# A change to a kernel

A Trainium2 kernel in raw Bass. Each change is traced through the code before it is run; then its result is given, and at the end why.

## The inputs

From the reference program:

~~~python
D_MODEL = 1024
BATCH = 1
SEQ = 2048
DEPTH = 1
GRID_W = 64
CTX_LEN = 256
DN_HEADS = 4
DN_HEAD_DIM = 128
DN_WIDTH = DN_HEADS * DN_HEAD_DIM
DN_CHUNK = 64
DN_CONV_W = 3
HY_WIDTH = 256
HY_BANDS = 16
HY_EMB = 1 + 2 * HY_BANDS
HY_ORDER = 64
HY_CONV_W = 3
HY_TARGET = 1e-2
HY_FAST = 0.3
HY_SLOW = 1.5
SC_WIDTH = 256
SC_CONV_W = 3
N_BRANCH = 3
A_COLS = 4 * DN_WIDTH + 4 * DN_HEADS
B_OFF = A_COLS
C_OFF = B_OFF + 3 * HY_WIDTH
G_OFF = C_OFF + 3 * SC_WIDTH
N_IN = G_OFF + N_BRANCH * D_MODEL
N_EXPERTS = 16
CAPACITY_FACTOR = 2
EXPERT_FF = 768
NORM_EPS = 1e-6
kernel_name = "hybrid_deltanet_hyena_shortconv_ecmoe_diffusion"
~~~

The reference program's inputs, by name, type and shape:

~~~text
x: float32 [1, 2048, 1024]
c: float32 [1, 1024]
ctx: float32 [1, 256, 1024]
c_ctx: float32 [1024]
ada_w: float32 [1, 1024, 6144]
ada_b: float32 [1, 6144]
norm1_g: float32 [1, 1024]
norm2_g: float32 [1, 1024]
w_in: float32 [1, 1024, 6672]
dn_conv_w: float32 [1, 3, 1536]
dn_a_log: float32 [1, 2, 4]
dn_dt_bias: float32 [1, 2, 4]
dn_norm_g: float32 [1, 128]
hy_conv_w: float32 [1, 3, 768]
hy_conv_b: float32 [1, 768]
hy_w1: float32 [1, 33, 64]
hy_b1: float32 [1, 64]
hy_w2: float32 [1, 64, 64]
hy_b2: float32 [1, 64]
hy_w3: float32 [1, 64, 512]
hy_freq: float32 [1, 64]
hy_d_bias: float32 [1, 256]
sc_conv_w: float32 [1, 3, 256]
w_branch_a: float32 [1, 512, 1024]
w_branch_b: float32 [1, 256, 1024]
w_branch_c: float32 [1, 256, 1024]
w_out: float32 [1, 1024, 1024]
router_w: float32 [1, 1024, 16]
exp_w_gate: float32 [1, 16, 1024, 768]
exp_w_up: float32 [1, 16, 1024, 768]
exp_w_down: float32 [1, 16, 768, 1024]
final_norm_g: float32 [1024]
~~~

## The kernel

This version passes the check below. Parts that the changes do not touch are left out, as marked.

~~~python
import math
from contextlib import ExitStack
import numpy as np
import concourse.bass as bass
from concourse import mybir
F32 = mybir.dt.float32
U32 = mybir.dt.uint32
ALU = mybir.AluOpType
ACT = mybir.ActivationFunctionType
AXX = mybir.AxisListType.X
ds = bass.ds
P = 128
# ... lines 13 to 19 left out
HEADS, HD = 4, 128
# ... lines 21 to 27 left out
STEPS = (CTX + SEQ) // P
# ... lines 29 to 38 left out
BLK = 16 * P + 16
# ... lines 40 to 44 left out
def shape_tables():
# ... lines 46 to 48 left out
    tri = np.stack([ui, li, su, sl], 1).astype(np.float32)
# ... lines 50 to 72 left out
    inv = top([gr, -gi], [gi, gr])
# ... lines 74 to 101 left out
def build(nc, A, out, stop=99):
    scr = lambda name, shape: nc.dram_tensor(name, shape, F32).ap()
# ... lines 104 to 106 left out
    nc_d, ti_d = scr("nc_d", (STEPS, 32 * BLK)), scr("ti_d", (4, 64 * BLK))
# ... lines 108 to 115 left out
    with ExitStack() as top:
        used = []
        def sem(name):
            used.append(nc.alloc_semaphore(name))
            return used[-1]
# ... lines 121 to 124 left out
        def sbt(stack, name, shape, dt=F32):
            return stack.enter_context(nc.sbuf_tensor(name, shape, dt))
        PS = [top.enter_context(nc.psum_tensor(f"bank{i}", [P, 512], F32)) for i in range(8)]
        settled = top.enter_context(nc.semaphore("settled"))
        def plainly(eng):
            eng.sem_inc(settled, 1)
# ... lines 131 to 148 left out
        with ExitStack() as st:
# ... lines 150 to 173 left out
            with nc.Block() as block:
# ... lines 175 to 216 left out
                def _(act):
# ... lines 218 to 256 left out
                    def to_hT(g):
                        tiles, off, s = groups[g]
# ... lines 259 to 290 left out
                def _(dve):
# ... lines 292 to 354 left out
                    def to_hT(g):
                        tiles, off, s = groups[g]
# ... lines 357 to 441 left out
        off = sbt(gst, "off", [P, 2, P])
        tri = sbt(gst, "tri", [P, 4, P])
        UI, LI, SU, SL = range(4)
        quads = [(tp, hp, kind) for tp in range(2) for hp in range(2) for kind in range(4)]
        NQ = len(quads)
        with_ctx = lambda Q: quads[Q][0] == 0 and quads[Q][2] < 3
        units, first = [], []
        for Q, (tp, hp, kind) in enumerate(quads):
# ... lines 450 to 453 left out
        NG = len(units)
# ... lines 455 to 459 left out
        turned_units = [g for g, u in enumerate(units) if u[1] in (1, 2)]
        conv_units = [g for g, u in enumerate(units) if u[1] < 3]
        norm_no = {g: q for q, g in enumerate(normed_units)}
        turn_no = {g: r for r, g in enumerate(turned_units)}
# ... lines 464 to 466 left out
        late_units = {}
        with ExitStack() as st:
            TB, YB, SB, NTB, RW = 3, 7, 4, 3, 3
# ... lines 470 to 475 left out
            yb = sbt(st, "yb", [P, YB, TW])
            s2 = sbt(st, "s2", [P, SB, TW])
            nat = sbt(st, "nat", [P, NTB, TW])
# ... lines 479 to 488 left out
            raw_in = [raw_in0] + [sem(f"raw_in{k}_d") for k in range(1, RW)]
            p1_mm, p5_mm, u2_mm, y_mm, u3_mm, z_mm, c21_mm, cx_mm = [sem(n + "_d") for n in ("p1_mm", "p5_mm", "u2_mm", "y_mm", "u3_mm", "z_mm", "c21_mm", "cx_mm")]
# ... lines 491 to 496 stand in the diff
            yb_st, nat_st = [sem(f"yb_st{b}") for b in range(YB)], [sem(f"nat_st{b}") for b in range(NTB)]
            X, Y, Z = lambda Q: PS[Q % 2], PS[2], PS[3]
# ... lines 499 to 504 left out
            def source(g):
                Q, i = quad_of[g], g - first[quad_of[g]]
# ... lines 507 to 509 left out
            def released(eng, g):
                if units[g][1] < 3:
                    eng.wait_ge(conv3, conv_no[g] + 1)
                else:
                    eng.wait_ge(conv1, g + 1)
# ... lines 515 to 519 left out
            def yb_stored(g):
                return 16 * sum(len(places(v)) for v in range(g % YB, g + 1, YB) if units[v][1] != 2)
            def nat_stored(r):
                return 16 * sum(len(places(turned_units[v])) for v in range(r % NTB, r + 1, NTB))
# ... lines 524 to 527 left out
            with ExitStack():
                @block.sync
                def _(sp):
# ... lines 531 to 534 left out
                    def store(g):
# ... lines 536 to 542 left out
                        if kind != 2:
                            dst = (qT_d, kT_d, None, sz_d)[kind]
                            for c in places(g):
                                sp.dma_start(dst[c:c + chunks, :, h, :].rearrange("c p t -> p c t"),
                                             yb[:, g % YB, 0:w].rearrange("p (c t) -> p c t", t=P)).then_inc(yb_st[g % YB], 16)
                        if kind in (1, 2):
# ... lines 549 to 551 left out
                            for c in places(g):
                                sp.dma_start(dst[c:c + chunks, :, h, :].rearrange("c p t -> p c t"),
                                             nat[:, r % NTB, 0:w].rearrange("p (c t) -> p c t", t=P)).then_inc(nat_st[r % NTB], 16)
# ... lines 555 to 557 left out
                    sp.dma_start(tri[:, :, :], A["t_tri"]).then_inc(gw_in, 16)
                    for r in range(4):
                        sp.dma_start(ti_d[r].rearrange("(p c) -> p c", p=P), A["t_zero"]).then_inc(img_ok, 16)
                    for Q in range(1, RW):
# ... lines 562 to 568 stand in the diff
                            sp.wait_ge(sums_ok, 9)
                            sp.dma_start(cr_d.rearrange("i r t -> r i t"), crs[:, :, :]).then_inc(img_ok, 16)
                        if Q + RW < NQ:
                            sp.wait_ge(c21_mm, Q + 1)
# ... lines 573 to 583 stand in the diff
                    def product(bank, lhs, rhs, first):
                        for k in range(4):
                            mm = pe.matmul(bank[:, :], lhs[:, k, :], rhs[:, k, :], start=first and k == 0, stop=k == 3, skip_group_check=not first)
                        return mm
                    def gate_rows(n):
                        off, w = gate_groups[n]
# ... lines 590 to 593 left out
                        for k in range(KD):
                            last = pe.matmul(PS[6 + n % 2][0:16, 0:w], wg[:, k, :], h_of(k, off, w), start=(k == 0), stop=(k == KD - 1))
                        last.then_inc(rows_mm, 1)
                    def gate_turn(n):
                        off, w = gate_groups[n]
                        pe.wait_ge(rows_cp, n + 1)
                        for j in range(w // P):
                            c = off // P + j
                            last = pe.transpose(PS[5][:, c * 16:(c + 1) * 16], gT[0:16, n % 2, j * P:(j + 1) * P], eye[0:16, 0:16])
                        last.then_inc(gates_tr, 1)
                    def gate_sums():
# ... lines 605 to 609 left out
                        for i, m in enumerate((UI, LI, SL, SU, None, None)):
# ... lines 611 to 653 left out
                    for Q in range(NQ):
# ... lines 655 to 677 left out
                        pe.wait_ge(p1s_ok, Q + 1)
# ... lines 679 to 711 left out
                        product(X(Q), w(Q, 1, 1), T4, False).then_inc(c21_mm, 1)
# ... lines 713 to 719 left out
                def _(act):
# ... lines 721 to 753 left out
                    def centre(g):
# ... lines 755 to 757 left out
                        if i < 4:
                            act.wait_ge((c11_ok, c22_ok, c12_ok, c21_mm)[i], Q + 1)
# ... lines 760 to 777 left out
                    def square(g):
# ... lines 779 to 782 left out
                        act.activation(s2[:, q % SB, 0:w], yb[:, g % YB, 0:w], ACT.Square).then_inc(sq_ok, 1)
# ... lines 784 to 789 left out
                    def to_nat(g):
                        r, w = turn_no[g], width(units[g][2])
                        act.wait_ge(tr_mm, r + 1)
                        if r >= NTB:
                            act.wait_ge(nat_st[r % NTB], nat_stored(r - NTB))
                        act.activation(nat[:, r % NTB, 0:w], PS[6 + r % 2][:, 0:w], ACT.Copy).then_inc(nat_ok, 1)
# ... lines 796 to 807 left out
                    def gate_rows(n):
                        off, w = gate_groups[n]
# ... lines 810 to 813 left out
                    for Q in range(NQ):
                        late = in_turn(Q)
                        kept(p1s, X(Q), p1_mm, c11_ok, p1s_ok, Q)
# ... lines 817 to 835 left out
                        behind([first[Q]])
                        if Q == 0:
                            gate_rows(4)
                        behind([first[Q] + 1])
                        if with_ctx(Q):
                            context(Q)
# ... lines 842 to 848 stand in the diff
                        else:
                            pool.wait_ge(conv1, g + 1)
# ... lines 851 to 856 stand in the diff
                        dve.wait_ge(raw_in[Q % RW], 16 * (Q // RW + 1))
                        if Q >= 1:
                            dve.wait_ge(p5_mm, Q)
# ... lines 860 to 887 left out
                    def token4(p):
                        dve.wait_ge(t2_ok, p + 1)
                        if p:
                            dve.wait_ge(c21_mm, NQ // 2)
# ... lines 892 to 912 left out
                    def silu(g):
# ... lines 914 to 916 left out
                        if v >= 0 and units[v][1] != 2:
                            dve.wait_ge(yb_st[v % YB], yb_stored(v))
                        if v in turn_no:
                            dve.wait_ge(tr_mm, turn_no[v] + 1)
                        dve.tensor_tensor(yb[:, g % YB, 0:w], tmp[:, g % TB, 0:w], sg[:, g % TB, 0:w], ALU.mult).then_inc(y_ok, 1)
                    def normed(g):
# ... lines 923 to 925 left out
                        dve.scalar_tensor_tensor(yb[:, g % YB, 0:w], yb[:, g % YB, 0:w], scale, s2[:, q % SB, 0:w],
                                                 ALU.mult, ALU.mult).then_inc(yn_ok, 1)
                    def behind(slots):
                        for s in slots:
                            if s in conv_no:
                                conv(s)
                            if 1 <= s <= NG:
# ... lines 933 to 941 left out
                    def gate_inputs():
# ... lines 943 to 945 left out
                        link(dve.tensor_scalar_max(beta[:, :, :], gl[:, :, 0:8], CLAMP))
                        dve.wait_ge(gw_in, 48)
# ... lines 948 to 953 stand in the diff
                        link(dve.tensor_scalar_add(gt[:, :, :], ge[:, :, :], 2.0))
                        link(dve.reciprocal(gt[:, :, :], gt[:, :, :]))
# ... lines 956 to 1004 left out
                    late_units["dve"] = lambda: behind(range(first[NQ - 1] + 2, NG + 4))
# ... lines 1006 to 1012 left out
        with ExitStack() as st:
            NL = len(LEVELS)
            AHEAD, DEEP = 4, 5
# ... lines 1016 to 1021 left out
            CR, R, S, O, TTF = big("CR", 2), big("R", 2), big("S", 2), sbt(st, "O", [P, 2, 2, HEADS, P]), big("TTF", 2)
            kT, qT, kN, vN, T = [sbt(st, n, [P, 2, 2, HEADS, P]) for n in ("kT", "qT", "kN", "vN", "T")]
            V = big("V", 2)
            E1, Tq, TTm = [sbt(st, n, [P, HEADS, P]) for n in ("E1", "Tq", "TTm")]
            Tb = sbt(st, "Tb", [P, 2, 2, 256])
            negc = sbt(st, "negc", [P, NCH, 8])
            shared = gm[:, :, :].rearrange("p k c -> p (k c)")
            nb = [shared[:, r * 256:(r + 1) * 256] for r in range(2)]
            raw_u = [shared[64:128, 512 + r * 256:512 + (r + 1) * 256] for r in range(2)]
            prod, unit = sbt(st, "prod", [P, 64]), shared[:, 1024:1280]
# ... lines 1032 to 1038 stand in the diff
            TR_mm, v_ok, upd_mm, out_mm, sx_ok, s_ok, o_ok = sem("TR_mm"), sem("v_ok"), sem("upd_mm"), sem("out_mm"), sem("sx_ok"), sem("s_ok"), sem("o_ok")
            heads = range(HEADS)
            b4 = lambda bank: PS[bank][:, :].rearrange("p (h c) -> p h c", c=P)
            mask4 = lambda m: m.unsqueeze(1).to_broadcast([P, HEADS, P])
            def mixed(v, b, h, n, first):
                at = v[:, first, h, :]
                step = (1 - 2 * first) * HEADS * P + b
# ... lines 1046 to 1052 left out
            cum_rows = lambda f, d: attn(f, d) if f < 2 else R[:, d] if f == 3 else CR[:, d]
            cum_sem = lambda f: cr_in[f // 2 if f < AHEAD else f % 2]
            cum_loads = lambda f: 64 if f < AHEAD else 64 + 32 * ((f - AHEAD) // 2 + 1)
            HALF = 8
            ROWS = 16
            INV = 3 + 2 * (ROWS - 2) + 1
            grid = lambda v: v.rearrange("q (i c) -> q i c", c=ROWS)
            turned_grid = lambda v: v.rearrange("q (c i) -> q i c", c=ROWS)
            def solve(eng, b, half):
                x, t, n = nb[b % 2], Tb[:, b % 2, 0, :], [b * INV + (0 if half == 0 else 3 + 2 * (HALF - 1))]
                def link(ins):
                    n[0] += 1
                    ins.then_inc(inv, 1)
                    eng.wait_ge(inv, n[0])
                if half == 0:
                    if b >= 1:
                        eng.wait_ge(inv, n[0])
                    eng.wait_ge(nb_in[b % 2], 64 * (b // 2 + 1))
                    if b == 0:
                        eng.wait_ge(lv_in, 32)
                    if b >= 2:
                        for w in range(2):
                            eng.wait_ge(tb_st[w], 32 * (b - 1))
                    link(eng.tensor_copy(t, unit))
                    link(eng.tensor_copy(grid(x[64:128, :]), turned_grid(raw_u[b % 2])))
                    link(eng.tensor_scalar(grid(t)[:, 1:ROWS, 0], x[:, 1:ROWS], -1.0, None, ALU.mult))
                for k in (range(1, HALF) if half == 0 else range(HALF, ROWS - 1)):
                    area = [P, ROWS - 1 - k, k + 1]
                    work = prod[:, 0:(ROWS - 1 - k) * (k + 1)].rearrange("q (i c) -> q i c", c=k + 1)
                    link(eng.tensor_tensor(work, x[:, k * ROWS + k + 1:(k + 1) * ROWS].unsqueeze(2).to_broadcast(area), grid(t)[:, k:k + 1, 0:k + 1].to_broadcast(area), ALU.mult))
                    link(eng.tensor_tensor(grid(t)[:, k + 1:ROWS, 0:k + 1], grid(t)[:, k + 1:ROWS, 0:k + 1], work, ALU.subtract))
                if half == 1:
                    link(eng.tensor_copy(grid(Tb[64:128, b % 2, 1, :]), turned_grid(t[64:128, :])))
# ... lines 1086 to 1088 left out
                return ((0, 4, 5, 2, 3), (0, 4, 5, 2, 3), (0, 0, 1, 6, 7), (0, 4, 5, 6, 7))[f][what]
            with ExitStack():
                @block.sync
# ... lines 1092 to 1106 stand in the diff
                    def load_sums(f):
                        for d in range(2):
                            if f >= AHEAD:
                                sp.wait_ge(Em_ok, nth(0 if f == AHEAD else f - 1, d))
                            sp.dma_start(cum_rows(f, d), sums_of(f, d).rearrange("h t -> (h t)").unsqueeze(0).to_broadcast([P, HEADS * P])).then_inc(cum_sem(f), 16)
# ... lines 1112 to 1123 left out
                    def store_gram(f):
                        sp.wait_ge(nc_ok, f + 1)
                        sp.dma_start(nc_d[f].rearrange("(h r) -> h r", r=8 * BLK)[:, 0:P * P].rearrange("h (s c) -> s h c", c=P), Nc[:, f % AHEAD]).then_inc(nc_st[f % 2], 16)
                    def load_blocks(b):
                        for w in range(2):
                            f = 2 * b + w
                            sp.wait_ge(nc_st[w], 16 * (b + 1))
                            if b >= 2:
                                sp.wait_ge(inv, (b - 1) * INV)
                            sp.dma_start(nb[b % 2][32 * w:32 * w + 32, :].rearrange("q (i c) -> q i c", c=ROWS), padded(nc_d[f])[:, :, 0:ROWS]).then_inc(nb_in[b % 2], 16)
                            sp.dma_start(raw_u[b % 2][32 * w:32 * w + 32, :].rearrange("q (i c) -> q i c", c=ROWS), padded(nc_d[f])[:, :, 0:ROWS]).then_inc(nb_in[b % 2], 16)
                    def store_blocks(b):
                        sp.wait_ge(inv, (b + 1) * INV)
                        for w in range(2):
                            m = 2 * b + w
                            if m >= 4:
                                sp.wait_ge(t_in[w], 16 * (b - 1))
                            for d in range(2):
                                sp.dma_start(padded(ti_d[m % 4, d * 32 * BLK:(d + 1) * 32 * BLK])[:, :, 0:ROWS],
                                             Tb[64 * d + 32 * w:64 * d + 32 * w + 32, b % 2, d].rearrange("q (i c) -> q i c", c=ROWS)).then_inc(tb_st[w], 16)
                    def load_inverse(m):
                        sp.wait_ge(tb_st[m % 2], 32 * (m // 2 + 1))
                        if m >= 2:
                            sp.wait_ge(F_tr, m - 1)
                        sp.dma_start(T[:, m % 2].rearrange("p d h t -> p (d h) t"),
                                     ti_d[m % 4].rearrange("(e r) -> e r", r=8 * BLK)[:, 0:P * P].rearrange("e (c t) -> c e t", t=P)).then_inc(t_in[m % 2], 16)
# ... lines 1150 to 1152 left out
                            sp.dma_start(chunked(o_d[d], s, d), O[:, s % 2, d]).then_inc(o_st[s % 2], 16)
                    unit_store = late_units["store"]
                    sp.wait_ge(img_ok, 80)
# ... lines 1156 to 1164 stand in the diff
                    load_sums(3)
                    store_gram(0)
# ... lines 1167 to 1181 stand in the diff
                    load_sums(4)
                    load_front(4)
                    for s in range(STEPS):
# ... lines 1185 to 1189 left out
                        if s % 2 and s + 2 < STEPS:
                            load_inverse(s + 2)
                        if s + AHEAD + 1 < STEPS:
                            load_sums(s + AHEAD + 1)
                            load_front(s + AHEAD + 1)
# ... lines 1195 to 1198 left out
                        if s % 2 == 0 and s + 2 < STEPS:
                            store_blocks((s + 2) // 2)
                            load_inverse(s + 2)
# ... lines 1202 to 1213 left out
                def _(pe):
# ... lines 1215 to 1218 left out
                    def key_product(f, d):
# ... lines 1220 to 1222 left out
                        elif f == 2:
                            pe.wait_ge(conv1, NG)
                            pe.wait_ge(conv3, len(conv_units))
                        elif f < AHEAD:
                            pe.wait_ge(n_ok, nth(f // 2, d))
                        elif d == 0:
                            pe.wait_ge(at_ok, nth(f - 1, 1))
                        else:
                            pe.wait_ge(n_ok, nth(f, 0))
                        mm4(front_bank(f, 1 + d), kF[:, f % 2, d], kF[:, f % 2, d]).then_inc(kk_mm, 1)
                    def query_product(f, d):
                        if f == 0:
                            pe.wait_ge((c11_ok, c12_ok)[d], NQ)
                        elif f == 2:
                            pe.wait_ge(nat_ok, len(turned_units))
                        elif f < AHEAD:
                            pe.wait_ge(at_ok, nth(f - 1, d))
                        elif d == 0:
                            pe.wait_ge(n_ok, nth(f, 1))
                        else:
                            pe.wait_ge(at_ok, nth(f, 0))
                        mm4(front_bank(f, 3 + d), kF[:, f % 2, d], qF[:, f % 2, d]).then_inc(kq_mm, 1)
                    def merge_inner(m, l):
                        v, b = T[:, m % 2], LEVELS[l]
                        if l == 0:
                            pe.wait_ge(t_in[m % 2], 16 * (m // 2 + 1))
                            pe.wait_ge(nc_ok, m + 1)
# ... lines 1250 to 1301 left out
                    pe.wait_ge(nc_ok, AHEAD - 1)
                    merge_inner(0, 0)
                    merge_outer(0, 0)
                    pe.wait_ge(at_ok, nth(AHEAD - 1, 1))
# ... lines 1306 to 1350 left out
                def _(act):
                    def decay(f, d):
                        act.wait_ge(cm_ok, nth(f, d))
# ... lines 1354 to 1363 left out
                    def other_halves(m, l):
                        b = LEVELS[l]
                        if l == 0:
                            act.wait_ge(t_in[m % 2], 16 * (m // 2 + 1))
                        else:
                            act.wait_ge(up_ok, level(m, l - 1))
                        act.activation(Tq[:, :, :].rearrange("p h (n t b) -> p (h n) t b", t=2, b=b), mixed(T[:, m % 2], b, 0, HEADS, 1), ACT.Copy).then_inc(Tq_ok, 1)
# ... lines 1371 to 1386 left out
                            decay(f, d)
                    late_units["act"]()
# ... lines 1389 to 1394 stand in the diff
                    for s in range(STEPS):
                        f, m = s + AHEAD, s + 1
# ... lines 1397 to 1410 left out
                                turned(m, l)
                @block.gpsimd
# ... lines 1413 to 1419 stand in the diff
                        for d in range(2):
                            pool.wait_ge(ldv[s % 2], 64 * (s // 2 + 1))
                            pool.tensor_tensor(kN[:, s % 2, d], kN[:, s % 2, d], per_token(erest, s, d), ALU.mult).then_inc(kd_ok, 1)
# ... lines 1423 to 1429 stand in the diff
                    pool.wait_ge(inv, INV)
                    decayed_keys(0)
                    for d in range(2):
                        masked(AHEAD, d)
                    solve(pool, 1, 0)
                    for s in range(STEPS):
# ... lines 1436 to 1438 left out
                        if s % 2 == 0 and s + 2 < STEPS:
                            solve(pool, (s + 2) // 2, 1)
                        if f + 1 < STEPS:
                            for d in range(2):
                                masked(f + 1, d)
                        if s + 1 < STEPS:
                            decayed_keys(s + 1)
                        if s % 2 and f < STEPS:
# ... lines 1447 to 1456 stand in the diff
                        if d and f >= 1:
                            dve.wait_ge(nc_ok, f)
# ... lines 1459 to 1461 left out
                        last.then_inc(n_ok, 1)
                    def gram_sum(f):
                        dve.wait_ge(n_ok, nth(f, 1))
                        dve.tensor_tensor(Nc[:, f % AHEAD], Nc[:, f % AHEAD], N2[:, :, :], ALU.add).then_inc(nc_ok, 1)
                    def attention(f, d):
                        dve.wait_ge(kq_mm, nth(f, d))
                        dve.tensor_tensor(attn(f, d), attn(f, d), b4(front_bank(f, 3 + d)), ALU.mult).then_inc(at_ok, 1)
                    def rest(s, d):
                        dve.wait_ge(k_mm, nth(s, d))
                        dve.wait_ge(ldv[s % 2], 64 * (s // 2 + 1))
                        if s == 0 and d == 0:
                            dve.wait_ge(neg_ok, 2)
# ... lines 1474 to 1484 left out
                    def crossed(m, l):
                        dve.wait_ge(P_mm, level(m, l))
                        dve.tensor_tensor(E1[:, :, :], b4(0), mask4(lv[:, l, :]), ALU.mult).then_inc(P_ok, 1)
                    def joined(m, l):
                        b = LEVELS[l]
                        dve.wait_ge(U_mm, level(m, l))
                        t = mixed(T[:, m % 2], b, 0, HEADS, 0)
                        dve.tensor_tensor(t, t, PS[2][:, :].rearrange("p (n t b) -> p n t b", t=2, b=b), ALU.subtract).then_inc(up_ok, 1)
                    def front(f):
                        for d in range(2):
                            gram(f, d)
# ... lines 1496 to 1505 stand in the diff
                        gram_sum(f)
                    for f in range(2):
                        for d in range(2):
# ... lines 1509 to 1519 stand in the diff
                        crossed(0, l)
                        joined(0, l)
# ... lines 1522 to 1561 left out
        with ExitStack() as st:
# ... lines 1563 to 1567 left out
            def load_filter(eng, buf, b, done):
                rows = h_d.rearrange("(q m) c -> q m c", m=PAIRS)
                eng.dma_start(buf[0:64], rows[:, NB * b:NB * (b + 1), 0:HW]).then_inc(done, 16)
                for j in range(NB):
                    eng.dma_start(buf[64:P, j, :], rows[:, -(NB * b + j) % PAIRS, HW:2 * HW]).then_inc(done, 16)
# ... lines 1573 to 1578 left out
            p1_mm, p5_mm, c11_mm, u2_mm, c12_mm, u3_mm, c21_mm = [sem(n + "_h") for n in ("p1_mm", "p5_mm", "c11_mm", "u2_mm", "c12_mm", "u3_mm", "c21_mm")]
            s1_ok, s2_ok, s3_ok, s4_ok, t1_ok, t2_ok, t3_ok, t4_ok = [sem(n + "_h") for n in ("s1_ok", "s2_ok", "s3_ok", "s4_ok", "t1_ok", "t2_ok", "t3_ok", "t4_ok")]
            p1s_ok, p5s_ok, u2s_ok, c11_ok, c12_ok, c22_ok, x_free = [sem(n + "_h") for n in ("p1s_ok", "p5s_ok", "u2s_ok", "c11_ok", "c12_ok", "c22_ok", "x_free")]
# ... lines 1582 to 1619 left out
            with nc.Block() as block:
                @block.sync
                def _(sp):
# ... lines 1623 to 1636 left out
                    for q in range(1, NQ + 1):
                        p, kind = quads[q - 1]
                        if q + 1 < NQ:
                            sp.wait_ge(c21_mm, q)
                            load_raw(q + 1)
                        if q + 1 == NQ:
                            sp.wait_ge(c21_mm, q)
# ... lines 1644 to 1655 left out
                def _(pe):
# ... lines 1657 to 1674 left out
                    for q in range(NQ):
# ... lines 1676 to 1689 left out
                        pe.wait_ge(p1s_ok, q + 1)
# ... lines 1691 to 1713 left out
                        product(X(q), w(q, 1, 1), T4, False).then_inc(c21_mm, 1)
                @block.scalar
                def _(act):
# ... lines 1717 to 1725 left out
                    def middle(q, i):
# ... lines 1727 to 1736 left out
                        act.wait_ge((c11_ok, c12_ok, c22_ok, c21_mm)[i], q + 1)
# ... lines 1738 to 1779 left out
                def _(dve):
# ... lines 1781 to 1796 left out
                    def product_of(q, i):
                        if quads[q][1] != 5:
                            return
                        if i == 3:
                            dve.wait_ge(c21_mm, q + 1)
# ... lines 1802 to 1811 left out
                    def post(q, i):
                        p, kind = quads[q]
                        h, c = places[i]
                        if kind in (3, 4):
                            if i == 3:
                                dve.wait_ge(c21_mm, q + 1)
# ... lines 1818 to 1873 left out
                    def t4(p):
                        dve.wait_ge(t2_ok, p + 1)
                        if p:
                            dve.wait_ge(c21_mm, QP * p)
# ... lines 1878 to 2000 left out
        TILES = SEQ // P
# ... lines 2002 to 2006 left out
        with ExitStack() as st:
# ... lines 2008 to 2019 left out
            with nc.Block() as block:
                @block.sync
                def _(sp):
# ... lines 2023 to 2027 left out
                    def load_block(n):
                        if n >= RS:
                            sp.wait_ge(f_mm, n - RS + 1)
                        for s, done in ((0, s_in), (1, hz_in)):
                            sp.dma_start(sp_in[:, n % RS, s], fa_d[s, 2 * n:2 * n + 2].rearrange("k r n c -> (r n) k c")).then_inc(done[n % RS], 16)
# ... lines 2033 to 2149 left out
        with ExitStack() as st:
# ... lines 2151 to 2159 left out
            TB = TILES // NBLK
# ... lines 2161 to 2253 left out
        with ExitStack() as st:
# ... lines 2255 to 2262 left out
            p1_mm, p5_mm, c11_mm, u2_mm, c12_mm, u3_mm, c21_mm, o_mm = [sem(n) for n in ("p1_mm", "p5_mm", "c11_mm", "u2_mm", "c12_mm", "u3_mm", "c21_mm", "o_mm")]
            s1_ok, s2_ok, s3_ok, s4_ok = [sem(n) for n in ("s1_ok", "s2_ok", "s3_ok", "s4_ok")]
            t1_ok, t2_ok, t3_ok, t4_ok = [sem(n) for n in ("t1_ok", "t2_ok", "t3_ok", "t4_ok")]
            p1s_ok, p5s_ok, u2s_ok, c11_ok, c12_ok, c22_ok = [sem(n) for n in ("p1s_ok", "p5s_ok", "u2s_ok", "c11_ok", "c12_ok", "c22_ok")]
# ... lines 2267 to 2289 left out
            with nc.Block() as block:
                @block.sync
                def _(sp):
# ... lines 2293 to 2302 left out
                    for q in range(1, NQ + 1):
                        p, cp, j = quads[q - 1]
                        if q + 1 < NQ:
                            sp.wait_ge(c21_mm, q)
# ... lines 2307 to 2328 left out
                def _(pe):
# ... lines 2330 to 2345 left out
                    for q in range(NQ):
# ... lines 2347 to 2363 left out
                        pe.wait_ge(p1s_ok, q + 1)
# ... lines 2365 to 2380 left out
                        product(X(q), w(q, 1, 1), T4, False).then_inc(c21_mm, 1)
# ... lines 2382 to 2409 left out
                def _(dve):
# ... lines 2411 to 2456 left out
                    def t4(p):
                        dve.wait_ge(t2_ok, p + 1)
                        dve.wait_ge(c21_mm, QP * p)
# ... lines 2460 to 2531 left out
        with ExitStack() as st:
# ... lines 2533 to 2544 left out
            p1_mm, p5_mm, c11_mm, u2_mm, c12_mm, u3_mm, c21_mm = [sem(n + "_o") for n in ("p1_mm", "p5_mm", "c11_mm", "u2_mm", "c12_mm", "u3_mm", "c21_mm")]
            s1_ok, s2_ok, s3_ok, s4_ok = [sem(n + "_o") for n in ("s1_ok", "s2_ok", "s3_ok", "s4_ok")]
            t4_ok = sem("t4_ok_o")
            p1s_ok, p5s_ok, u2s_ok, c11_ok, c12_ok, c22_ok, c21_ok, xa_ok = [sem(n + "_o") for n in ("p1s_ok", "p5s_ok", "u2s_ok", "c11_ok", "c12_ok", "c22_ok", "c21_ok", "xa_ok")]
# ... lines 2549 to 2554 left out
            with nc.Block() as block:
# ... lines 2556 to 2588 left out
                def _(pe):
# ... lines 2590 to 2609 left out
                    for m in range(NP):
# ... lines 2611 to 2631 left out
                        pe.wait_ge(p1s_ok, m + 1)
# ... lines 2633 to 2652 left out
                        product(X(m), a(m, 1, 1), T4, False).then_inc(c21_mm, 1)
# ... lines 2654 to 2805 left out
        with ExitStack() as st:
# ... lines 2807 to 2828 left out
            p1_mm, p5_mm, u2_mm, y_mm, u3_mm, z_mm, c21_mm = [sem(n + "_e") for n in ("p1_mm", "p5_mm", "u2_mm", "y_mm", "u3_mm", "z_mm", "c21_mm")]
            s1_ok, s2_ok, s3_ok, s4_ok, first_ok = [sem(n + "_e") for n in ("s1_ok", "s2_ok", "s3_ok", "s4_ok", "first_ok")]
            p1s_ok, p5s_ok, u2s_ok, c11_ok, c22_ok, c12_ok, x_free = [sem(n + "_e") for n in ("p1s_ok", "p5s_ok", "u2s_ok", "c11_ok", "c22_ok", "c12_ok", "x_free")]
# ... lines 2832 to 2838 left out
            n_in, n_sq, n_ln, n_rt, n_ok, n_st, d_mm = [sem(f"tok_in{t}") for t in range(TILES)], sem("n_sq"), sem("n_ln"), sem("n_rt"), sem("n_ok_x"), sem("n_st"), sem("d_mm_x")
# ... lines 2840 to 2870 left out
            with nc.Block() as block:
                @block.sync
                def _(sp):
                    sp.dma_start(h2_d[:, D:D + NE].rearrange("(t p) e -> p t e", p=P), aff[:, :, :]).then_inc(aff_st, 16)
                    for n in range(NM):
                        if n == 3:
                            sp.wait_ge(slots_ok, 3)
                        if n >= 4:
                            sp.wait_ge(c21_mm, n - 3)
# ... lines 2880 to 2884 left out
                    def store_tokens(t):
                        sp.wait_ge(n_ok, t + 1)
# ... lines 2887 to 2890 left out
                    sp.wait_ge(c21_mm, 3 * LAST + 1)
# ... lines 2892 to 2905 left out
                def _(dve):
# ... lines 2907 to 3027 left out
                    def sum4(n):
                        dve.wait_ge(s2_ok, n)
                        dve.wait_ge(c21_mm if n % 3 == 0 else z_mm, n)
# ... lines 3031 to 3065 left out
                    def normed(*tiles):
                        for t in tiles:
                            dve.wait_ge(n_rt, t + 1)
                            dve.scalar_tensor_tensor(tokens(t), tokens(t), sf[:, t, :], fgb[:, :], ALU.mult, ALU.mult).then_inc(n_ok, 1)
                    def up_half(e):
# ... lines 3071 to 3088 left out
                        if e == LAST:
                            dve.wait_ge(c21_mm, n + 1)
# ... lines 3091 to 3479 left out
~~~

## The check

Each version is built for the chip and then run in the instruction-level simulator with its race detector on. The run must end, and the outputs must be finite and agree with the reference within bounds. A version can fail by a data race, a semaphore race, a deadlock, NaN or inf, wrong values, a read of memory that it has not written, or a refusal by the build. The simulator fills memory that was never written with NaN and refuses most reads of bytes that still belong to an earlier tile.

## Change 1, to the kernel above

~~~diff
--- before.py
+++ after.py
@@ -491,6 +491,7 @@
             s1_ok, s2_ok, s3_ok, s4_ok, t1_ok, t2_ok, t3_ok, t4_ok = [sem(n + "_d") for n in ("s1_ok", "s2_ok", "s3_ok", "s4_ok", "t1_ok", "t2_ok", "t3_ok", "t4_ok")]
             p1s_ok, p5s_ok, u2s_ok, c11_ok, c22_ok, c12_ok, cx_ok = [sem(n + "_d") for n in ("p1s_ok", "p5s_ok", "u2s_ok", "c11_ok", "c22_ok", "c12_ok", "cx_ok")]
             conv1, conv2, conv3 = sem("conv1"), sem("conv2"), sem("conv3")
+            neg_ok = sem("neg_ok")
             clamp_ok, sig1, sig2, sig3 = sem("clamp_ok"), sem("sig1"), sem("sig2"), sem("sig3")
             y_ok, sq_ok, sum_mm, rn1, rn2 = sem("y_ok"), sem("sq_ok"), sem("sum_mm"), sem("rn1"), sem("rn2")
             yn_ok, tr_mm, nat_ok = sem("yn_ok"), sem("tr_mm"), sem("nat_ok")
@@ -562,7 +563,7 @@
                         load(Q)
                     done = 0
                     for Q in range(NQ):
-                        while done < first[Q] - 4:
+                        while done < (first[Q] - 4 if Q + 1 < NQ else first[Q - 1] - 4):
                             store(done)
                             done += 1
                         if Q == SUMS_AT + 2:
@@ -573,11 +574,11 @@
                             if with_ctx(Q):
                                 sp.wait_ge(cx_mm, ctx_no[Q] + 1)
                             load(Q + RW)
-                    def stored():
+                    def stored(eng):
                         for b in range(YB):
-                            sp.wait_ge(yb_st[b], yb_stored(max(v for v in range(b, NG, YB))))
+                            eng.wait_ge(yb_st[b], yb_stored(max(v for v in range(b, NG, YB))))
                         for b in range(NTB):
-                            sp.wait_ge(nat_st[b], nat_stored(max(v for v in range(b, len(turned_units), NTB))))
+                            eng.wait_ge(nat_st[b], nat_stored(max(v for v in range(b, len(turned_units), NTB))))
                     late_units["store"], late_units["first"], late_units["stored"] = store, done, stored
                 @block.tensor
                 def _(pe):
@@ -842,7 +843,7 @@
                     late_units["act"] = lambda: behind(range(first[NQ - 1] + 2, NG + 6))
                 @block.gpsimd
                 def _(pool):
-                    for g in range(NG):
+                    def clamped(g):
                         w = width(units[g][2])
                         if units[g][1] < 3:
                             pool.wait_ge(conv3, conv_no[g] + 1)
@@ -851,6 +852,9 @@
                         if g >= TB:
                             pool.wait_ge(y_ok, g - TB + 1)
                         pool.tensor_scalar_max(sg[:, g % TB, 0:w], tmp[:, g % TB, 0:w], CLAMP).then_inc(clamp_ok, 1)
+                    for g in range(first[NQ - 1]):
+                        clamped(g)
+                    late_units["pool"] = clamped
                 @block.vector
                 def _(dve):
                     def sum1(Q):
@@ -948,6 +952,7 @@
                         link(dve.tensor_tensor(gx[:, :, :], gl[:, :, 8:16], over(dtb), ALU.add))
                     def gate_values():
                         dve.wait_ge(ga, 1)
+                        dve.tensor_scalar(off[:, :, :], tri[:, UI:UI + 2, :], -1.0, 1e30, ALU.add, ALU.mult).then_inc(neg_ok, 1)
                         link(dve.tensor_scalar_add(beta[:, :, :], beta[:, :, :], 1.0))
                         link(dve.reciprocal(beta[:, :, :], beta[:, :, :]))
                         dve.wait_ge(ga, 4)
@@ -1032,7 +1037,7 @@
             ldf, ldk, ldv, o_st = [[sem(f"{name}{r}") for r in range(2)] for name in ("ldf", "ldk", "ldv", "o_st")]
             lv_in, nc_st, nb_in, tb_st, t_in = sem("lv_in"), [sem("nc_st0"), sem("nc_st1")], [sem("nb_in0"), sem("nb_in1")], [sem("tb_st0"), sem("tb_st1")], [sem("t_in0"), sem("t_in1")]
             cr_in, cm_ok, Em_ok, kk_mm, kq_mm = [sem("cr_in0"), sem("cr_in1")], sem("cm_ok"), sem("Em_ok"), sem("kk_mm"), sem("kq_mm")
-            at_ok, n_ok, nc_ok, inv, neg_ok = sem("at_ok"), sem("n_ok"), sem("nc_ok"), sem("inv"), sem("neg_ok")
+            at_ok, n_ok, nc_ok, inv = sem("at_ok"), sem("n_ok"), sem("nc_ok"), sem("inv")
             P_mm, P_ok, U_mm, up_ok, T_tr, TT_ok = sem("P_mm"), sem("P_ok"), sem("U_mm"), sem("up_ok"), sem("T_tr"), sem("TT_ok")
             Tq_ok, F_tr, fin_ok = sem("Tq_ok"), sem("F_tr"), sem("fin_ok")
             kd_ok, k_mm, q_mm, o1_ok, r_ok = sem("kd_ok"), sem("k_mm"), sem("q_mm"), sem("o1_ok"), sem("r_ok")
@@ -1092,15 +1097,19 @@
                 def _(sp):
                     chunked = lambda src, s, d: src[chunk(s, d)]
                     padded = lambda v: v.rearrange("(q r) -> q r", r=BLK)[:, 0:ROWS * P].rearrange("q (i c) -> q i c", c=P)
-                    def load_front(f):
+                    def load_keys_front(f):
                         if f >= 2:
                             sp.wait_ge(kq_mm, nth(f - 2, 1))
                         for d in range(2):
                             sp.dma_start(kF[:, f % 2, d], chunked(kT_d, f, d)).then_inc(ldf[f % 2], 16)
+                    def load_queries_front(f):
                         if f == 1:
                             sp.wait_ge(c21_mm, NQ)
                         for d in range(2):
                             sp.dma_start(qF[:, f % 2, d], chunked(qT_d, f, d)).then_inc(ldf[f % 2], 16)
+                    def load_front(f):
+                        load_keys_front(f)
+                        load_queries_front(f)
                     def sums_of(f, d):
                         half, c = divmod(chunk(f, d), NCH // 2)
                         return cr_d[2 * d + half, c * 8 + d * 4:c * 8 + d * 4 + 4]
@@ -1156,9 +1165,12 @@
                     sp.wait_ge(cx_mm, len(ctx_no))
                     load_sums(0)
                     load_sums(1)
-                    sp.wait_ge(c21_mm, NQ - 1)
+                    sp.wait_ge(p1s_ok, NQ)
                     load_front(0)
-                    load_front(1)
+                    load_keys_front(1)
+                    for g in range(late_units["first"], first[NQ - 1] - 4):
+                        unit_store(g)
+                    load_queries_front(1)
                     sp.dma_start(lv[:, :, :], A["t_lv"]).then_inc(lv_in, 16)
                     sp.dma_start(unit.rearrange("q (i c) -> q i c", c=ROWS), A["t_eye"][0:ROWS, 0:ROWS].unsqueeze(0).to_broadcast([P, ROWS, ROWS])).then_inc(lv_in, 16)
                     load_sums(2)
@@ -1167,15 +1179,13 @@
                     store_gram(1)
                     load_blocks(0)
                     load_front(2)
-                    for g in range(late_units["first"], NG):
+                    for g in range(first[NQ - 1] - 4, NG):
                         unit_store(g)
                     load_front(3)
-                    late_units["stored"]()
+                    late_units["stored"](sp)
                     load_keys(0)
                     load_values(0)
                     store_gram(2)
-                    store_blocks(0)
-                    load_inverse(0)
                     load_inverse(1)
                     store_gram(3)
                     load_blocks(1)
@@ -1389,6 +1399,16 @@
                     for f in range(2, AHEAD):
                         for d in range(2):
                             decay(f, d)
+                    act.wait_ge(inv, INV)
+                    padded = lambda v: v.rearrange("(q r) -> q r", r=BLK)[:, 0:ROWS * P].rearrange("q (i c) -> q i c", c=P)
+                    for w in range(2):
+                        for d in range(2):
+                            act.dma_start(padded(ti_d[w, d * 32 * BLK:(d + 1) * 32 * BLK])[:, :, 0:ROWS],
+                                          Tb[64 * d + 32 * w:64 * d + 32 * w + 32, 0, d].rearrange("q (i c) -> q i c", c=ROWS)).then_inc(tb_st[w], 16)
+                    act.wait_ge(tb_st[0], 32)
+                    late_units["stored"](act)
+                    act.dma_start(T[:, 0].rearrange("p d h t -> p (d h) t"),
+                                  ti_d[0].rearrange("(e r) -> e r", r=8 * BLK)[:, 0:P * P].rearrange("e (c t) -> c e t", t=P)).then_inc(t_in[0], 16)
                     for l in range(NL):
                         other_halves(0, l)
                         turned(0, l)
@@ -1413,7 +1433,7 @@
                 def _(pool):
                     def masked(f, d):
                         pool.wait_ge(cum_sem(f), cum_loads(f))
-                        if f == 2 and d == 0:
+                        if f == 0 and d == 0:
                             pool.wait_ge(neg_ok, 1)
                         pool.tensor_tensor(cum_rows(f, d), cum_rows(f, d), mask4(off[:, d, :]), ALU.add).then_inc(cm_ok, 1)
                     def decayed_keys(s):
@@ -1423,7 +1443,11 @@
                     def decayed_state(s, d):
                         pool.wait_ge(q_mm, nth(s, d))
                         pool.tensor_tensor(S[:, d], S[:, d], per_token(etot, s, d), ALU.mult).then_inc(sx_ok, 1)
-                    pool.wait_ge(cm_ok, 4)
+                    for f in range(2):
+                        for d in range(2):
+                            masked(f, d)
+                    for g in range(first[NQ - 1], NG):
+                        late_units["pool"](g)
                     for f in range(2, AHEAD):
                         for d in range(2):
                             masked(f, d)
@@ -1447,10 +1471,6 @@
                             solve(pool, (s + 3) // 2, 0)
                 @block.vector
                 def _(dve):
-                    def masked(f, d):
-                        dve.wait_ge(cum_sem(f), cum_loads(f))
-                        dve.wait_ge(neg_ok, 1)
-                        dve.tensor_tensor(cum_rows(f, d), cum_rows(f, d), mask4(off[:, d, :]), ALU.add).then_inc(cm_ok, 1)
                     def gram(f, d):
                         dve.wait_ge(kk_mm, nth(f, d))
                         dve.wait_ge(Em_ok, nth(f, d))
@@ -1496,10 +1516,6 @@
                         gram_sum(f)
                         for d in range(2):
                             attention(f, d)
-                    dve.tensor_scalar(off[:, :, :], tri[:, UI:UI + 2, :], -1.0, 1e30, ALU.add, ALU.mult).then_inc(neg_ok, 1)
-                    for f in range(2):
-                        for d in range(2):
-                            masked(f, d)
                     for f in range(2):
                         for d in range(2):
                             gram(f, d)
@@ -1509,11 +1525,11 @@
                             attention(f, d)
                     late_units["dve"]()
                     dve.wait_ge(c21_mm, NQ)
+                    solve(dve, 0, 0)
+                    solve(dve, 0, 1)
                     for d in range(2):
                         dve.memset(S[:, d], 0.0).then_inc(s_ok, 1)
                     dve.tensor_scalar(negc[:, :, :], egc[:, :, :], -1.0, None, ALU.mult).then_inc(neg_ok, 1)
-                    solve(dve, 0, 0)
-                    solve(dve, 0, 1)
                     front(2)
                     front(AHEAD - 1)
                     for l in range(NL):
~~~

### Trace

1. Hunks in order.
- `neg_ok` is created in the projection stage instead of the delta stage.
- The SP loop stops storing at `first[NQ-2]-4` when `Q` is last.
- `stored` takes an engine.
- Pool's clamp loop becomes `clamped(g)` and runs to `first[NQ-1]`; the rest is registered as `late_units["pool"]`.
- `off` is written in `gate_values`.
- `load_front` is split into keys and queries.
- SP waits `p1s_ok >= NQ` instead of `c21_mm >= NQ-1`, and a band of unit stores sits between the keys and queries of front 1.
- SP loses `store_blocks(0)` and `load_inverse(0)`; Act issues those DMAs.
- Pool does `masked` for f = 0, 1, then the late clamps; DVE loses those masks.
- DVE runs `solve(0)` before the `S` memset and `negc`.

2. Numbers. There are 16 quads. With four units each, plus one in each of the six context quads (the building lines are omitted), `first[8]` = 38, `first[13]` = 58, `first[14]` = 62, `first[15]` = 66 and NG = 70. The SP loop now ends at done = 58 for both Q = 14 and Q = 15. The new band stores 58..61 and the late loop stores 62..69. Every unit is stored once, in ascending order, so the cumulative `yb_stored` and `nat_stored` counts still fit.

3. `neg_ok`. The `off` write gives 1 and `negc` gives 2, both on DVE. `masked(0, 0)` waits for 1, which covers every later mask on Pool's queue. `rest(0, 0)` waits for 2 before `negc` is used. Can the value 1 arrive from `negc` first? No: `gate_values` is far earlier in DVE order and its increment is the first one.

4. Is `tri` loaded when `off` is computed? The `tri` load increments `gw_in`, and `gate_inputs` waits `gw_in >= 48` before `gate_values` divides. The other `gw_in` loads are in omitted lines. A partial DMA count would be unsafe, because the Trainium skill (DMA page) says increments of DMAs sharing a semaphore mix; 48 is consistent with two gate loads plus `tri`. The membership is not fully printed. `off` has its own `gst` allocation, and no printed line writes it in between. `to_hT` and `gate_rows` bind a local `off`, not this one.

5. Pool masks. `masked(0..1)` waits `cum_sem` = `cr_in[0]` at 64, four loads, from `load_sums(0)` and `load_sums(1)`. Pool then increments `cm_ok` to 4, and f = 2, 3 continue on the same queue, so `nth(f, d)` order holds. The operands are `cum_rows` and `off`, written by SBUF DMA and DVE, so there is no PSUM operand on Pool. The removed `cm_ok >= 4` wait only kept Pool behind DVE's masks, which now sit on Pool itself.

6. Could delaying clamps 66..69 close a cycle? Pool needs `load_sums(0)` and `load_sums(1)` first. SP reaches those after stores up to 57, `img_ok >= 80` (four zero stores and the `cr_d` store), and `cx_mm`, whose contexts lie in tp = 0. None needs clamp 66. So Pool passes, clamps 66 onward, and DVE and Act can finish any slot that wants them. `clamped(g)` still waits `conv1`/`conv3` and `y_ok` at g-2; the DVE and Act loops supply these, except `conv1` of the last two units, which late Act work supplies, and Act gets there through `cm_ok`, which is already 4.

7. The store band and the ring. `silu(g)` waits for the store of g-7: `silu(65)` needs 58, `silu(66)` needs 59. Those stores now come after `p1s_ok >= 16`. Does `p1s_ok` 16 need `silu(65)`? On Act, `kept(p1s, ...)` is the first printed action of iteration 15, ahead of `behind([first[Q]])`, slot 66. The slots up to 65 are the previous quad's. DVE's `1 <= s <= NG` form suggests unit s-1 at slot s, so slot 65 needs `silu(64)`, whose ring predecessor 57 is stored in the loop. The exact body is omitted, but the printed bounds give no cycle. For nat, `to_nat` of 61 needs the nat store of 58, earlier in the same band.

8. Does the band wait for something reached only through front 1? Query load 1 follows store 61. The old SP stream issued store 61 before `load_sums(0)`, so 61 could finish without any front work. The new waits before it are `img_ok` and `cx_mm`, closed in step 6, and `p1s_ok`, closed in step 7. No cycle.

9. Overwrites. `load_front(0)` and the keys of front 1 now wait `p1s_ok >= 16`. That follows PE's first product of quad 15, and the TensorE page says matmuls complete in order, so `c21_mm` 15 is implied. The queries of front 1 keep `c21_mm >= NQ`. `load_sums(0)` and `load_sums(1)` still wait for `cx_mm` but no longer follow stores 58..61. Does `attn` overlap a buffer whose use those stores proved finished? The definition of `attn` and the memory layout are omitted; the printed guard is `cx_mm`. This stays a residual risk, not a finding.

10. DRAM reads. Fronts 0 and 1 appear to read the context chunks, whose units are from tp = 0, rings ago; `silu` waits on `yb_st` proved those stores complete. `load_front(2)` still follows the stores of quad 13, 58..61, as it did, and is still behind `nc_ok` 2 through `store_gram(1)`. The completion facts available there are unchanged in kind.

11. Act's inverse traffic. `act.wait_ge(inv, INV)` follows both halves of DVE's solve. Four stores give `tb_st[0]` = 32 and `tb_st[1]` = 32. The zero fill of `ti_d` is ordered through SP's `img_ok`, `load_blocks`, `nb_in` and `inv`. Act waits `tb_st[0] >= 32` before reading `ti_d[0]`, as the DMA page requires, since queue order does not order a DMA's read after an earlier DMA's write. `late_units["stored"](act)` waits for every yb and nat store before `T[:, 0]` is overwritten. SP's `load_inverse(1)` waits `tb_st[1] >= 32`.

12. Can another increment satisfy Act's wait on `tb_st[0]`? `store_blocks(1)` waits `inv >= 2*INV`, finished by Pool's `solve(1, 1)` at s = 0. Lines 1436 to 1438 precede it and are omitted; the likely `decayed_state` waits `q_mm`, which follows PE's merge of T[0] and so `t_in[0]` 16 and Act's load. With that, the increments are ordered. `t_in[0]`'s next increment, by `load_inverse(2)`, waits `F_tr >= 1`, after the first is consumed.

13. Cycle on Act? `solve(0)` needs `nb_in`, which SP's `load_blocks(0)` gives before stores 62..69. Those need only Act's and DVE's late units, both earlier on their queues. `load_front(2)` and `load_front(3)` need `kq_mm` 2 and 4, products of fronts 0 and 1. Act then proceeds, and PE gets `t_in[0]`.

14. The DVE reorder. `solve(0)` still follows the late units and `c21_mm >= NQ`. The `S` memset and `negc` come before `front(2)` as before, and their users wait `s_ok` and `neg_ok` 2. The starting `inv` count is 0 for b = 0 and Pool's solve(1) waits INV, so the counts match.

15. The forecast is a pass. The riskiest new access is Act's load into `T[:, 0]`, closed by `act.wait_ge(tb_st[0], 32)` together with `late_units["stored"](act)`. What remains is a possible overlap under the earlier `load_sums`, a data race if it exists, and then a ring deadlock around units 58..61.

Verdict before the run: it passes the check (chance of passing: 77 in 100).

### Result

The version passed the check. It also gave the right result on a Trainium2 chip.

## Why change 1 passed

A near version failed with a data race:

~~~text
RaceCondition: Single-core race (core 0)
WRITE(Tq) without proper synchronization with prior op READ(nat) that updates nat_st2 to 272, but this WRITE only waited on nat_st2 >= 256. The prior op is SDMA packets on HWDGE queue of SP (qSPDynamicHW) engines 0,1,2,3,4,5,6,7,8,9,10,11,12,13,14,15 (#169 on engine 0).
Prior Instruction I-4652 :  SP DMACopy wait:S[nat_ok]>=39 out=[dt.float32@vN_d_set+917760:[[512, 128], [65536, 4], [1, 128]]] in=[dt.float32@nat_set+1024:[[1536, 128], [128, 4], [1, 128]]] queue=qSPDynamicHW mode=Copy oob_is_err=True cce_op=AluOpType.bypass single_packet=False ant_dge_precooked=True  update:S[nat_st2]+=16
[cut]
~~~

From that version to this one:

~~~diff
--- before.py
+++ after.py
@@ -575,9 +575,9 @@
                                 sp.wait_ge(cx_mm, ctx_no[Q] + 1)
                             load(Q + RW)
-                    def stored():
+                    def stored(eng):
                         for b in range(YB):
-                            sp.wait_ge(yb_st[b], yb_stored(max(v for v in range(b, NG, YB))))
+                            eng.wait_ge(yb_st[b], yb_stored(max(v for v in range(b, NG, YB))))
                         for b in range(NTB):
-                            sp.wait_ge(nat_st[b], nat_stored(max(v for v in range(b, len(turned_units), NTB))))
+                            eng.wait_ge(nat_st[b], nat_stored(max(v for v in range(b, len(turned_units), NTB))))
                     late_units["store"], late_units["first"], late_units["stored"] = store, done, stored
                 @block.tensor
@@ -1183,5 +1183,5 @@
                         unit_store(g)
                     load_front(3)
-                    late_units["stored"]()
+                    late_units["stored"](sp)
                     load_keys(0)
                     load_values(0)
@@ -1407,4 +1407,5 @@
                                           Tb[64 * d + 32 * w:64 * d + 32 * w + 32, 0, d].rearrange("q (i c) -> q i c", c=ROWS)).then_inc(tb_st[w], 16)
                     act.wait_ge(tb_st[0], 32)
+                    late_units["stored"](act)
                     act.dma_start(T[:, 0].rearrange("p d h t -> p (d h) t"),
                                   ti_d[0].rearrange("(e r) -> e r", r=8 * BLK)[:, 0:P * P].rearrange("e (c t) -> c e t", t=P)).then_inc(t_in[0], 16)
~~~

The easiest place to break was Act's first write of `Tq` in `other_halves(0, 0)`. The message shows that this write conflicts with a late read of `nat`, so the two share bytes; the layout is not printed.

Before the change, SP ran `stored()` ahead of `load_inverse(0)`. Act's wait on `t_in[0]` therefore stood behind every unit store. Once Act issues that load itself, `t_in[0]` no longer carries SP's waits, and `inv` and `tb_st[0]` do not cover the late `nat` store.

The near version shows the gap. I-4652 reads `nat` and raises `nat_st2` to 272, but the `Tq` write had only waited for 256. The likely source of that 256 is Act's own ring wait in `to_nat`. The two versions differ in behaviour by one line, `late_units["stored"](act)`; the other edits only give `stored` an engine. With it, Act waits for the final count of each `yb_st` and `nat_st` before it issues the load into `T[:, 0]`, and so before `Tq`.

The rule is on the Trainium skill's DMA page: only the full completion count shows that a DMA has finished. The message applies it to a read whose buffer is reused. The chip run is separate evidence for the passing version; no chip result is given for the near version.

The trace in hindsight. The forecast was right. Step 11 decided it with `late_units["stored"](act)`, but it named only `T[:, 0]`, not `Tq`, and missed that SP's waits had reached Act through `t_in[0]`.

Step 2 is false: "one in each of the six context quads". That gives 32 + 4 = 36 turned units, while I-4652 waits `nat_ok` >= 39. Two per context quad is likely: 40 turned units, `first[15]` = 72, NG = 76. The unit numbers in steps 6 to 10, 13 and 15 built on it fall too; their order arguments do not depend on it. Step 13 is also incomplete where it says the late stores need only Act's and DVE's late units: they need PE's late units and Pool's late clamps as well; step 6 covers the clamps.

Steps 4, 7, 9, 10 and 12 leaned on left-out lines or guesses. The pass settles, for the simulator, the doubts about `tri`, the `load_sums` overlap and the ring.

To carry over. When a DMA moves to another engine's queue, list the waits that the old queue placed before it, and check every later write, scratch buffers included, that relied on them through the DMA's semaphore.
